# A change to a kernel

A Trainium2 kernel in raw Bass. Each change is traced through the code before it is run; then its result is given, and at the end why.

## The inputs

From the reference program:

~~~python
D_MODEL = 1024
BATCH = 1
SEQ = 1024
DEPTH = 2
DEC_BATCH = 1
DEC_SEQ = 64
PAST_LEN = 256
CHUNK = 64
Q_BLOCK = 128
N_EVEN = (DEPTH + 1) // 2
N_ODD = DEPTH // 2
HEAD_DIM = 64
H_A = 4
DK_A = HEAD_DIM
DV_A = 2 * HEAD_DIM
H_B = 8
DK_B = HEAD_DIM
H_C = D_MODEL // HEAD_DIM
C_PAST_CHUNKS = 8
C_BAND_PAST = C_PAST_CHUNKS * CHUNK
REL_CLIP = 256
D_FF = 4 * D_MODEL
NORM_EPS = 1e-6
A_QK = H_A * 2 * DK_A
A_V = H_A * DV_A
B_QK = H_B * DK_B
D_IN_EVEN = 2 * A_QK + A_V + 3 * B_QK + H_B
D_MIX = A_V + B_QK
NEG_INF = -1e30
kernel_name = 'hybrid_streaming_encoder_step'
_drawn_inputs = setup_inputs
def setup_inputs(seed: int = 0) -> dict:
    key = jax.random.key(seed)
    ks = jax.random.split(key, 32)
    def nrm(k, shape, scale=1.0):
        return scale * jax.random.normal(k, shape, jnp.float32)
    w_c = min(C_BAND_PAST, PAST_LEN)
    return {
        'x_prompt': nrm(ks[0], (BATCH, SEQ, D_MODEL)),
        'x_sample': nrm(ks[1], (DEC_BATCH, DEC_SEQ, D_MODEL)),
        'cache_a_k': nrm(ks[2], (N_EVEN, DEC_BATCH, PAST_LEN, H_A, 2 * DK_A)),
        'cache_a_v': nrm(ks[3], (N_EVEN, DEC_BATCH, PAST_LEN, H_A, DV_A)),
        'cache_b_k': nrm(ks[4], (N_EVEN, DEC_BATCH, PAST_LEN, H_B, DK_B)),
        'cache_b_v': nrm(ks[5], (N_EVEN, DEC_BATCH, PAST_LEN, H_B, DK_B)),
        'cache_b_logf': jax.nn.log_sigmoid(2.0 + nrm(ks[6], (N_EVEN, DEC_BATCH, PAST_LEN, H_B), 0.5)),
        'cache_c_k': nrm(ks[7], (N_ODD, DEC_BATCH, w_c, H_C, HEAD_DIM)),
        'cache_c_v': nrm(ks[8], (N_ODD, DEC_BATCH, w_c, H_C, HEAD_DIM)),
        'w_in_even': nrm(ks[9], (N_EVEN, D_MODEL, D_IN_EVEN), D_MODEL ** -0.5),
        'b_forget': 2.0 + nrm(ks[10], (N_EVEN, H_B), 0.1),
        'lam_q1': nrm(ks[11], (N_EVEN, DK_A), 0.1),
        'lam_k1': nrm(ks[12], (N_EVEN, DK_A), 0.1),
        'lam_q2': nrm(ks[13], (N_EVEN, DK_A), 0.1),
        'lam_k2': nrm(ks[14], (N_EVEN, DK_A), 0.1),
        'subln_g': 1.0 + nrm(ks[15], (N_EVEN, DV_A), 0.05),
        'w_out_even': nrm(ks[16], (N_EVEN, D_MIX, D_MODEL), D_MIX ** -0.5),
        'w_in_odd': nrm(ks[17], (N_ODD, D_MODEL, 3 * D_MODEL), D_MODEL ** -0.5),
        'rel_bias': nrm(ks[18], (N_ODD, H_C, 2 * REL_CLIP + 1), 0.5),
        'w_out_odd': nrm(ks[19], (N_ODD, D_MODEL, D_MODEL), D_MODEL ** -0.5),
        'g_pre_mix': 1.0 + nrm(ks[20], (DEPTH, D_MODEL), 0.05),
        'g_post_mix': 1.0 + nrm(ks[21], (DEPTH, D_MODEL), 0.05),
        'g_pre_ffn': 1.0 + nrm(ks[22], (DEPTH, D_MODEL), 0.05),
        'g_post_ffn': 1.0 + nrm(ks[23], (DEPTH, D_MODEL), 0.05),
        'w_ffn_up': nrm(ks[24], (DEPTH, D_MODEL, D_FF), D_MODEL ** -0.5),
        'w_ffn_down': nrm(ks[25], (DEPTH, D_FF, D_MODEL), D_FF ** -0.5),
    }
def setup_inputs(seed=0):
    import zlib
    import numpy as np
    out = dict(_drawn_inputs(seed))
    spreads = {}
    factors = {}
    for name, (base, spread) in spreads.items():
        noise = np.random.default_rng([zlib.crc32(name.encode()), seed]).standard_normal(out[name].shape)
        drawn = base * np.exp(spread * noise) if base else spread * noise
        out[name] = __import__('jax').numpy.asarray(drawn.astype(out[name].dtype))
    for name, factor in factors.items():
        out[name] = (out[name] * factor).astype(out[name].dtype)
    return out
~~~

## The kernel

This version passes the check below. Parts that the changes do not touch are left out, as marked.

~~~python
import concourse.bass as bass
from concourse import mybir
from contextlib import ExitStack, contextmanager
P = 128
D_MODEL, D_FF = 1024, 4096
KT_D = D_MODEL // P
N_PROMPT, N_SAMPLE, N_CACHE = 1024, 64, 256
TOK = N_PROMPT + N_SAMPLE
CHUNKS = [(0, 384), (384, 384), (768, 320)]
GROUPS = 8
FF_GROUPS = 8
KCOLS = N_PROMPT + N_CACHE + N_SAMPLE
# ... lines 13 to 52 left out
        self.att, self.g0, self.proj = att, g0, proj
        self.f, self.last, self.nxt = f, last, nxt
        self.base, self.unit, self.loaded = {}, 0, 0
        self.pace, self.order = (att, ORDER) if proj else ("last", ORDER_LAST)
    def at(self, i, name, k=0):
        v = self.base.get(name, 0) + k
        return v if self.reps == 1 else i * self.per.get(name, 0) + v
# ... lines 60 to 66 left out
def add(*counts):
# ... lines 68 to 72 left out
FROM_ONE = ("S", "ttr", "T", "tA", "tD", "pv", "oe", "oa", "ot", "ost")
def make_sections():
    out = []
    triple, quad = stage_loads(range(3)), stage_loads(range(4))
    def attention(layer, kind, g0, reps, proj):
        per = dict(qkhi=2, qklo=2, S=18, ttr=18, nm=18, ex=18, ri=9, T=10, tA=10, pv=9, oe=9,
                   bias=16 if kind == "A" else 32, vc=16, kst=16, vst=16, evD=9 * proj)
        if kind == "A":
            per.update(tD=1, cs=9, comb=9, ms=9, rs=9, on2=9, ot=9, oa=9)
        else:
            per.update(tD=10, sc=18)
        if kind == "C":
            per.update(cm=1)
        if proj:
            per = add(per, dict(D=9, whi=3, wlo=3, kc=16, ost=16), triple)
        else:
            per = add(per, dict(D=8, evA=8, whi=9, wlo=9, os0=16, os1=16, os2=16, os3=16, ohi=21, olo=21, o7h=3, o7l=3),
                      stage_loads([3]), quad, quad)
        out.append(Section("ATT", layer, reps, per, units=3 if proj else 8, att=kind, g0=g0, proj=proj))
    for layer in (0, 1):
# ... lines 93 to 99 stand in the diff
            attention(1, "C", 8, 7, True)
            attention(1, "C", 15, 1, False)
        out.append(Section("OUT", layer, 1, add(dict(D=16, evA=16, whi=8, wlo=8), quad, quad), units=8))
        for f, reps in ((0, 1), (1, FF_GROUPS - 2), (FF_GROUPS - 1, 1)):
            last = f == FF_GROUPS - 1
            nxt = 4 if not last else 3 if layer == 0 else 0
            per = add(dict(D=36, evD=36, uhi=12, um=12, uu=12, whi=4 + nxt, wlo=4 + nxt), quad, stage_loads(range(nxt)))
            out.append(Section("FF", layer, reps, per, units=8, f=f, last=last, nxt=nxt))
    base, unit, loaded = add(dict(whi=4, wlo=4), quad, {name: 1 for name in FROM_ONE}), 0, 4
    for s in out:
        s.base, s.unit, s.loaded = dict(base), unit, loaded
        unit += s.reps * s.units
        loaded += s.reps * s.per["wlo"]
        base = add(base, {name: v * s.reps for name, v in s.per.items()})
    assert base["wlo"] == unit == loaded
    return out, base, unit
# ... lines 116 to 118 left out
NORMS = {0: dict(pre=("pre_mix", 0)), 1: dict(post=("post_mix", 0), pre=("pre_ffn", 0)),
         2: dict(post=("post_ffn", 0), pre=("pre_mix", 1)), 3: dict(post=("post_mix", 1), pre=("pre_ffn", 1)),
         4: dict(post=("post_ffn", 1))}
# ... lines 122 to 124 left out
GAINS = [(which, layer) for which in ("pre_mix", "post_mix", "pre_ffn", "post_ffn") for layer in (0, 1)]
def nth_of(n, c, part):
# ... lines 127 to 145 stand in the diff
    "dve": dict(post_st=(0.9, 5.1, 8.9), post_m0=(1.75, 6.9, 9.75), post_a0=(1.8, 8.1, 9.8), post_m1=(2.75, 9.1, 10.75), post_a1=(2.8, 9.2, 10.8)),
    "pe": dict(post_stat=(0.75, 5.75, 8.75), post_bc=(2, 6.75, 9.75)),
    "pool": dict(post_load=(-2.9, -2.8, -2.7), post_pow=(1, 5.2, 9), post_store=(3.6, 9.5)),
# ... lines 149 to 152 left out
    at = [(t, c, what) for what, ticks in plan[engine].items() for c, t in enumerate(ticks)]
# ... lines 154 to 164 left out
def build_program(nc, x_in, w_in, gains_in, subg_in, bf_in, lam_in, kcache, vcache, logf_cache, alibi, rel_bias,
# ... lines 166 to 169 left out
    with ctx:
# ... lines 171 to 179 left out
        XH, XL = own("XH", [P, 8 * TOK], f32r), own("XL", [P, 8 * TOK], f32r)
# ... lines 181 to 183 left out
        ident, ones = own("ident", [P, P]), own("ones", [P, P])
# ... lines 185 to 195 left out
        XRES, _ = place("XRES", r, [P, 8 * TOK])
        U, _ = place("U", r, [P, 8 * TOK], f32r)
# ... lines 198 to 202 left out
        TS, _ = place("TS", z2, [P, 2, 384])
# ... lines 204 to 220 left out
        ZF, _ = place("ZF", f0, [8, KCOLS])
        FA, _ = place("FA", f0 + KCOLS * 4, [8, KCOLS])
        LF, f1 = place("LF", f0 + 4 * N_PROMPT * 4, [8, KCOLS])
        assert f0 + 2 * KCOLS * 4 <= r + xb + 8 * CHUNKS[0][1] * 4 and f1 <= f0 + (4 * N_PROMPT + 2 * 8 * P) * 4
        ZZ, f1 = place("ZZ", f0 + (4 * N_PROMPT + 2 * 8 * P) * 4, [8, KCOLS])
# ... lines 226 to 228 left out
        NC, _ = place("NC", f0 - KCOLS * 4, [8, KCOLS])
# ... lines 230 to 233 left out
        nc_scr = nc.dram_tensor("nc_scr", (8, KCOLS), f32).ap()
        rel_t = nc.dram_tensor("rel_scr", (16, 768), f32)
        toep_scr = nc.dram_tensor("toep_scr", (16, P, C_BAND), f32).ap()
        ps = ctx.enter_context(nc.psum_tensor("ps", [P, 8, 512], f32))
        def semaphore(name):
            return ctx.enter_context(nc.semaphore("s_" + name))
        names = ("D evA evD "
                 "ld0 ld1 ld2 whi wlo "
                 "qkhi qklo kc vc kst vst bias cm "
# ... lines 243 to 245 left out
                 "ost os0 os1 os2 os3 ohi olo o7h o7l "
                 "uhi um uu").split()
        sem = {n: semaphore(n) for n in names}
# ... lines 249 to 255 stand in the diff
                eng.wait_ge(sem[name], value)
        @contextmanager
# ... lines 258 to 263 left out
        def ct(buf, c, k, n=1):
            o, w = CHUNKS[c]
            return buf[:, 8 * o + k * w:8 * o + (k + n) * w]
        def gain(which, k):
# ... lines 268 to 292 left out
        def _(sp):
# ... lines 294 to 301 left out
            sp.dma_start(G[:, :], gains_in).then_inc(sem["gain"], 16)
            h = 4 * CHUNKS[0][1]
            for k, name in enumerate(("x0h", "xi0")):
                sp.dma_start(ct(XRES, 0, 4 * k, 4), x_in[:, k * h:(k + 1) * h]).then_inc(sem[name], 16)
                sp.dma_start(WS[k][:, :], w_in[k, :, :]).then_inc(sem[f"ld{k}"], 16)
            sp.dma_start(WS[2][:, :], w_in[2, :, :]).then_inc(sem["ld2"], 16)
            for dst, src in ((ident, ident_in), (below, below_in), (above, above_in), (subg, subg_in), (bF, bf_in)):
                sp.dma_start(dst[:, :], src).then_inc(sem["const"], 16)
            for c in (1, 2):
# ... lines 311 to 314 left out
                sp.dma_start(ct(XRES, c, 0, 8), x_in[:, 8 * o:8 * (o + w)]).then_inc(sem[f"xi{c}"], 16)
            sp.dma_start(RB0[:, :], rel_bias).then_inc(sem["rbias"], 16)
            for sec in SECTIONS:
                if sec.kind == "T0":
                    wait(sp, "uu", sec.at(None, "uu"))
                    sp.dma_start(KT[:, N_PROMPT:N_PROMPT + N_CACHE], kcache[GROUPS * sec.layer, :, :]).then_inc(sem["kc"], 16)
                    for u in range(3):
                        load_unit(sec, None, u, u, (1, 4, 4)[u] if sec.layer == 0 else 3)
                    if sec.layer == 0:
                        sp.wait_ge(sem["ps"], 3)
                        sp.dma_start(LF[:, N_PROMPT:N_PROMPT + N_CACHE], logf_cache).then_inc(sem["fl"], 16)
                        for k in range(4):
                            sp.dma_start(LQ[:, k, :], lam_in[k:k + 1, :].to_broadcast([P, 64])).then_inc(sem["fl"], 16)
                        sp.wait_ge(sem["rel"], 3)
                        sp.dma_start(rel_t.ap(), RB1[:, :]).then_inc(sem["rels"], 16)
                elif sec.kind == "ATT":
                    first = sec.g0 % GROUPS == 0
                    if first:
                        norms_over(sp, sec)
                    def bias(sec, i):
                        g = sec.g0 + i
                        wait(sp, "ttr", sec.at(i, "ttr"))
# ... lines 337 to 343 stand in the diff
                            if sec.att == "B":
                                row = bass.AP(nc_scr.tensor, (2 * (g - 4) + m) * KCOLS, [[0, P], [1, KCOLS]])
                                sp.dma_start(BIAS[:, m, :], row).then_inc(sem["bias"], 16)
                            elif sec.att == "C":
                                sp.dma_start(BIAS[:, m, 0:C_BAND], toep_scr[2 * (g - 8) + m, :, :]).then_inc(sem["bias"], 16)
                    def values(sec, i):
                        wait(sp, "pv", sec.at(i, "pv"))
                        sp.dma_start(V[:, 8:10, :], vcache[sec.g0 + i, :, :, :]).then_inc(sem["vc"], 16)
                    for i in range(sec.reps):
                        g = sec.g0 + i
                        if first and i == 0:
                            bias(sec, i)
                            values(sec, i)
                            if sec.layer == 0:
                                sp.wait_ge(sem["rels"], 16)
                                sp.dma_start(toep_scr, bass.AP(rel_t, P - 1, [[768, 16], [-1, P], [1, C_BAND]])).then_inc(sem["toep"], 16)
                                sp.dma_start(vband_out, vcache[8:16, :, :, :]).then_inc(sem["vb"], 16)
                        def heads(n, c, o0, o1):
                            t0, w = CHUNKS[c]
                            sp.wait_ge(sem["ost"], sec.at(i, "ost"))
                            sp.dma_start(ct(XL, c, o0, o1 - o0).bitcast(f32).rearrange("p (o w) -> p o w", w=w),
                                         o_scr[o0:o1, :, t0:t0 + w].rearrange("o p w -> p o w")).then_inc(sem[f"os{n}"], 16)
# ... lines 366 to 368 left out
                        wait(sp, "evD", sec.at(i, "evD"))
# ... lines 370 to 372 left out
                        if sec.proj:
                            for u in range(3):
                                load_unit(sec, i, u, u, 3)
                            sp.wait_ge(sem["qkhi"], sec.at(i, "qkhi", 2))
                            sp.wait_ge(sem["qklo"], sec.at(i, "qklo", 2))
                            sp.wait_ge(sem["kst"], sec.at(i, "kst", 16))
                            sp.dma_start(KT[:, N_PROMPT:N_PROMPT + N_CACHE], kcache[g + 1, :, :]).then_inc(sem["kc"], 16)
# ... lines 380 to 401 left out
            for k in range(0, KT_D, 2):
                sp.wait_ge(sem["ya"], k // 2 + 1)
                sp.dma_start(y_out[:, 8 * o + k * w:8 * o + (k + 2) * w], ct(ACC, 2, k, 2)).then_inc(sem["yst"], 16)
# ... lines 405 to 411 stand in the diff
                sp.wait_ge(sem[f"xst{c}"], 48 if c == 2 else 64)
        @block.gpsimd
        def _(pool):
            def lo_unit(sec, i, k, u):
                pool.wait_ge(sem["whi"], sec.pick(i, sec.loaded + k + 1, sec.per["wlo"]))
                pool.tensor_tensor(WL[u][:, :], WS[STAGE[u]][:, :], WH[u][:, :].bitcast(f32), ALU.subtract)\
                    .then_inc(sem["wlo"], 1)
            def norm(n, c, what):
                o, w = CHUNKS[c]
                cols = slice(8 * o, 8 * (o + w))
                if what == "post_load" and n in (2, 4):
                    pool.wait_ge(sem["D"], section("FF", n // 2 - 1, True).at(None, "D", 12 + (8 * (c + 1) if n == 2 else 0)))
                    pool.wait_ge(sem[f"xst{c}"], 16 * (n - 1))
                    dst = ct(XRES, c, 0, 8) if n == 2 else ct(XH, c, 0, 8).bitcast(f32)
# ... lines 426 to 431 left out
                elif what == "post_store":
                    pool.wait_ge(sem["xu"], 2 * nth_of(n, c, "post") + 2)
                    if n == 4:
                        pool.dma_start(y_out[:, cols], ct(ACC, c, 0, 8)).then_inc(sem[f"xst{c}"], 16)
                    else:
                        pool.dma_start(x_scr[n - 1][:, cols], ct(XRES, c, 0, 8)).then_inc(sem[f"xst{c}"], 16)
# ... lines 438 to 440 left out
            def sum_square(n, t):
# ... lines 442 to 446 left out
                else:
                    pool.wait_ge(sem["sum"], squares_at(n, t))
                    pool.tensor_tensor(PSO[:, o:o + w], PSO[:, o:o + w], SQ[:, t % 2, 0:w], ALU.add).then_inc(sem["sum"], 1)
            pool.memset(ones[:, :], 1.0).then_inc(sem["ones"], 1)
            pool.memset(halfpow[:, :], -0.5).then_inc(sem["ones"], 1)
            pool.wait_ge(sem["ones"], 2)
            for c in range(3):
                norm(0, c, "pre_pow")
            pool.wait_ge(sem["ps"], 3)
            pool.memset(ZZ[:, :], 0.0).then_inc(sem["zz"], 1)
            for sec in SECTIONS:
# ... lines 458 to 460 left out
                elif sec.kind == "ATT":
                    if sec.g0 % GROUPS == 0:
                        norms_over(pool, sec)
                        pool.memset(Qh[:, TOK:QCOLS].bitcast(f32), 0.0).then_inc(sem["pad"], 1)
                        pool.memset(Ql[:, TOK:QCOLS].bitcast(f32), 0.0).then_inc(sem["pad"], 1)
                        if sec.layer == 0:
                            pool.wait_ge(sem["flogf"], 2)
# ... lines 468 to 474 stand in the diff
                            pool.wait_ge(sem["ms"], sec.at(i, "ms", k + 1))
                            pool.tensor_tensor(RSO[:, q:q + 1], MS[:, q:q + 1], halfpow[:, 0:1], ALU.pow)\
                                .then_inc(sem["rs"], 1)
                        for k in range(9):
                            if sec.att == "A":
                                rstd(k)
                        if sec.proj:
                            pool.wait_ge(sem["wlo"], sec.pick(i, sec.loaded + 2, sec.per["wlo"]))
# ... lines 483 to 489 stand in the diff
                            lo_outputs(0)
                            lo_unit(sec, i, 0, 3)
# ... lines 492 to 497 left out
                elif sec.kind == "OUT":
                    n = 1 + 2 * sec.layer
                    for c, (t0, w) in enumerate(CHUNKS):
                        if c == 0:
                            pool.wait_ge(sem["S"], sec.at(None, "S"))
# ... lines 503 to 507 left out
                        pool.dma_start(ct(XRES, c, 0, 8), src[:, 8 * t0:8 * (t0 + w)]).then_inc(sem[f"xl{c}"], 16)
# ... lines 509 to 531 left out
        def _(act):
# ... lines 533 to 555 left out
                    act.wait_ge(sem["gain"], 16)
# ... lines 557 to 574 left out
            act.wait_ge(sem["ones"], 1)
# ... lines 576 to 593 left out
            act.wait_ge(sem["rbias"], 16)
            act.copy(RB1[:, 383:767], RB0[:, 129:513][:, ::-1]).then_inc(sem["rel"], 1)
            act.copy(RB1[:, 767:768], RB0[:, 128:129]).then_inc(sem["rel"], 1)
            act.copy(RB1[:, 0:383], RB0[:, 512:513].to_broadcast([16, 383])).then_inc(sem["rel"], 1)
            norm(0, 1, "pre_rb")
            norm(0, 2, "pre_rb")
            act.wait_ge(sem["const"], 80)
            for sec in SECTIONS:
                if sec.kind == "T0":
                    if sec.layer == 0:
                        hi_unit(sec, None, 0, 0, 1, sec.at(None, "D", 9))
                        act.wait_ge(sem["lamdot"], 2)
                        act.activation(LP[:, :], LP[:, :], ACT.Exp).then_inc(sem["lamexp"], 1)
                        act.wait_ge(sem["fabs"], 1)
                        act.activation(FA[:, 0:TOK], FA[:, 0:TOK], ACT.Exp, scale=-1.0).then_inc(sem["fexp"], 1)
                        act.wait_ge(sem["fexp"], 1)
                        act.activation(FA[:, 0:TOK], FA[:, 0:TOK], ACT.Ln, bias=1.0).then_inc(sem["flog"], 1)
# ... lines 611 to 614 left out
                elif sec.kind == "ATT":
                    kind = sec.att
                    if sec.g0 % GROUPS == 0:
                        norms_over(act, sec)
                        act.wait_ge(sem["lam"], 1)
                        act.wait_ge(sem["evD"], sec.base["evD"] - 2)
                        act.copy(Qh[:, 0:TOK], QT[:, :]).then_inc(sem["qkhi"], 1)
                        act.wait_ge(sem["evD"], sec.base["evD"] - 1)
                        act.wait_ge(sem["kc"], sec.base["kc"])
                        before = SECTIONS[SECTIONS.index(sec) - 1]
                        act.copy(Kh[:, :], KT[:, :]).then_inc(sem["qkhi"], 1)
# ... lines 626 to 628 left out
                    with runs(act, sec) as i:
# ... lines 630 to 632 left out
                            act.activation(PR[:, s % 2, m, 0:n], PR[:, s % 2, m, 0:n], ACT.Exp, bias=NM[:, q:q + 1],
                                           accum_out=L[:, q:q + 1]).then_inc(sem["ex"], 1)
# ... lines 635 to 641 stand in the diff
                        def empty_output(k):
                            act.wait_ge(sem["ot"], sec.at(i, "ot", k + 1))
# ... lines 644 to 648 left out
                        def output_hi(c, o):
                            n = 1 + c if c else o // 6
                            act.wait_ge(sem[f"os{n}"], sec.at(i, f"os{n}", 16))
                            act.copy(ct(XH, c, o), ct(XL, c, o).bitcast(f32)).then_inc(sem["ohi"], 1)
                        def last_output_hi(c):
                            t0, w = CHUNKS[c]
                            act.wait_ge(sem["oe"], sec.at(i, "oe", 3 * (c + 1)))
                            act.wait_ge(sem["D"], sec.at(i, "D"))
                            act.copy(ct(XH, c, 7), OT[:, t0:t0 + w]).then_inc(sem["o7h"], 1)
# ... lines 658 to 699 left out
                                    act.wait_ge(sem["S"], sec.at(i, "S", 18))
                                    act.wait_ge(sem["evD"], sec.at(i, "evD", 3))
                                    act.copy(Qh[:, 0:TOK], QT[:, :]).then_inc(sem["qkhi"], 1)
                                if s == 9:
                                    act.wait_ge(sem["evD"], sec.at(i, "evD", 6))
                                    act.wait_ge(sem["kc"], sec.at(i, "kc", 16))
                                    act.copy(Kh[:, :], KT[:, :]).then_inc(sem["qkhi"], 1)
# ... lines 707 to 741 left out
                            act.wait_ge(sem["evD"], sec.at(i, "evD", t + 1))
# ... lines 743 to 755 left out
                                act.wait_ge(sem["evD"], sec.at(i, "evD", 12 + v + 1))
# ... lines 757 to 767 left out
        def _(dve):
# ... lines 769 to 783 left out
                    dve.tensor_tensor(PSX[:, 0:w], ct(ACC, c, 0), ct(ACC, c, 1), ALU.add).then_inc(sem["ps"], 1)
# ... lines 785 to 853 left out
            def empty_qkv(c, u, bank):
                t0, w = CHUNKS[c]
                if u == 0:
                    dve.scalar_tensor_tensor(out=QT[:, t0:t0 + w], in0=bank[:, 0:w], scalar=0.125, in1=RB[:, t0:t0 + w],
                                             op0=ALU.mult, op1=ALU.mult).then_inc(sem["evD"], 1)
                elif u == 1 and c < 2:
                    dve.tensor_tensor(KT[:, t0:t0 + w], bank[:, 0:w], RB[:, t0:t0 + w], ALU.mult).then_inc(sem["evD"], 1)
# ... lines 861 to 863 left out
                        .then_inc(sem["evD"], 1)
                else:
                    dve.tensor_tensor(VT[:, t0:t0 + w], bank[:, 0:w], RB[:, t0:t0 + w], ALU.mult).then_inc(sem["evD"], 1)
            for name in ("ttr", "tD", "oe"):
                dve.nop().then_inc(sem[name], 1)
            dve.wait_ge(sem["gain"], 16)
# ... lines 870 to 886 left out
            dve.wait_ge(sem["const"], 80)
# ... lines 888 to 890 left out
            dve.tensor_scalar(subg[:, :], subg[:, :], 1.0 - LAM_INIT, None, ALU.mult).then_inc(sem["lam"], 1)
            for sec in SECTIONS:
                if sec.kind == "T0" and sec.layer == 0:
                    def empty_start(s):
                        c = s // 4
                        t0, w = CHUNKS[c]
                        scaled(0, c)
                        dve.wait_ge(sem["D"], sec.at(None, "D", s + 1))
                        if s % 4:
                            if s == 7:
                                dve.wait_ge(sem["rel"], 3)
# ... lines 902 to 915 left out
                    dve.wait_ge(sem["fl"], 80)
                    for k in range(2):
                        dve.tensor_tensor_reduce(out=LQ[:, 2 * k, :], in0=LQ[:, 2 * k, :], in1=LQ[:, 2 * k + 1, :],
                                                 scale=1.0, scalar=0.0, op0=ALU.mult, op1=ALU.add,
                                                 accum_out=LP[:, k:k + 1]).then_inc(sem["lamdot"], 1)
                    empty_start(8)
                    dve.wait_ge(sem["evG"], 3)
                    dve.tensor_scalar(ZF[:, 0:TOK], ZF[:, 0:TOK], bF[:, 0:1], None, ALU.add).then_inc(sem["fz"], 1)
                    dve.wait_ge(sem["fz"], 1)
                    dve.scalar_tensor_tensor(out=FA[:, 0:TOK], in0=ZF[:, 0:TOK], scalar=-1.0, in1=ZF[:, 0:TOK],
                                             op0=ALU.mult, op1=ALU.max).then_inc(sem["fabs"], 1)
                    low_weights(sec.loaded, 0)
                    empty_start(9)
                    dve.wait_ge(sem["lamexp"], 1)
                    dve.tensor_tensor(nlam[:, :], LP[:, 1:2], LP[:, 0:1], ALU.subtract).then_inc(sem["lam"], 1)
                    dve.wait_ge(sem["lam"], 2)
                    dve.tensor_scalar(nlam[:, :], nlam[:, :], -LAM_INIT, None, ALU.add).then_inc(sem["lam"], 1)
                    empty_start(10)
                    dve.wait_ge(sem["flog"], 1)
                    for t0, t1, to in ((0, N_PROMPT, 0), (N_PROMPT, TOK, N_PROMPT + N_CACHE)):
                        dve.scalar_tensor_tensor(out=LF[:, to:to + t1 - t0], in0=ZF[:, t0:t1], scalar=0.0, in1=FA[:, t0:t1],
                                                 op0=ALU.min, op1=ALU.subtract).then_inc(sem["flogf"], 1)
                elif sec.kind == "T0":
                    def empty_next(*steps):
                        for s in steps:
                            dve.wait_ge(sem["D"], sec.at(None, "D", s + 1))
                            scaled(2, s // 3)
                            empty_qkv(s // 3, s % 3, ps[:, s % 6, :])
                    def pieces(c, what):
                        for step in what.split():
# ... lines 946 to 957 stand in the diff
                        dve.wait_ge(sem["qkhi"], n)
                        dve.tensor_tensor(Ql[:, 0:TOK], QT[:, :], Qh[:, 0:TOK].bitcast(f32), ALU.subtract).then_inc(sem["qklo"], 1)
                    def low_keys(n):
                        dve.wait_ge(sem["qkhi"], n)
                        dve.tensor_tensor(Kl[:, :], KT[:, :], Kh[:, :].bitcast(f32), ALU.subtract).then_inc(sem["qklo"], 1)
                    if sec.g0 % GROUPS == 0:
# ... lines 964 to 983 stand in the diff
                            _, _, n, b0 = block_of(kind, sec.order[s])
                            q = 2 * (s % 2) + m
                            dve.wait_ge(sem["S"], sec.at(i, "S", 2 * s + m + 1))
                            dve.memset(hold[:, :], 0.0)
                            nb = banks_of(n)
                            dve.tensor_tensor_reduce(
                                out=PR[:, s % 2, m, 0:n].rearrange("p (b w) -> p b w", b=nb), in0=ps[:, 2 + 2 * m:2 + 2 * m + nb, 0:n // nb],
                                in1=BIAS[:, 0 if kind == "A" else m, b0:b0 + n].rearrange("p (b w) -> p b w", b=nb), scale=1.0, scalar=-3.0e38,
                                op0=ALU.add, op1=ALU.max, accum_out=M[:, q:q + 1]).then_inc(sem["ttr"], 1)
                            dve.wait_ge(sem["ttr"], sec.at(i, "ttr", 2 * s + m + 1))
                            dve.tensor_scalar(NM[:, q:q + 1], M[:, q:q + 1], -1.0, None, ALU.mult).then_inc(sem["nm"], 1)
# ... lines 995 to 1001 stand in the diff
                        def empty_output(k):
                            dve.wait_ge(sem["pv"], sec.at(i, "pv", k + 1))
                            q = 2 * (k % 2)
                            if kind != "A":
# ... lines 1006 to 1018 left out
                            dve.tensor_tensor_reduce(out=SQ[:, 0, 0:P], in0=on, in1=on, scale=1.0 / P, scalar=EPS,
                                                     op0=ALU.mult, op1=ALU.add, accum_out=MS[:, k % 2:k % 2 + 1]).then_inc(sem["ms"], 1)
                        def sums(s):
# ... lines 1022 to 1029 left out
                            else:
# ... lines 1031 to 1033 left out
                                dve.scalar_tensor_tensor(out=PR[:, s % 2, 0, 0:n], in0=PR[:, s % 2, 1, 0:n], scalar=CS[:, s % 2:s % 2 + 1],
                                                         in1=PR[:, s % 2, 0, 0:n], op0=ALU.mult, op1=ALU.add).then_inc(sem["comb"], 1)
                        def empty_dense(t):
                            u, c = t // 3, t % 3
                            dve.wait_ge(sem["D"], sec.at(i, "D", t + 1))
                            if u == 0:
                                dve.wait_ge(sem["qkhi"], sec.at(i, "qkhi", 1))
                            elif u == 1:
                                dve.wait_ge(sem["qkhi"], sec.at(i, "qkhi", 2))
# ... lines 1043 to 1051 left out
                        def low_unit(u):
# ... lines 1053 to 1055 left out
                            dve.tensor_tensor(WL[u][:, :], WS[u][:, :], WH[u][:, :].bitcast(f32), ALU.subtract).then_inc(sem["wlo"], 1)
# ... lines 1057 to 1063 left out
                        for s in range(11):
                            if s < 9:
                                wait(dve, "T", sec.at(i, "T", s if s >= 2 else 0))
                                scores(s, 0)
                                scores(s, 1)
# ... lines 1069 to 1080 stand in the diff
                                dve.wait_ge(sem["o7h"], sec.at(i, "o7h", c + 1))
                                dve.tensor_tensor(ct(XL, c, 7), OT[:, t0:t0 + w], ct(XH, c, 7).bitcast(f32), ALU.subtract)\
                                    .then_inc(sem["o7l"], 1)
                            if kind == "A" and s >= 2:
                                normed(s - 2)
                            if sec.proj and s == 8:
                                low_unit(0)
                                low_queries(sec.at(i, "qkhi", 3))
                            if sec.proj and s == 9:
                                low_unit(1)
                                low_keys(sec.at(i, "qkhi", 4))
                            if sec.proj:
                                for t in steps_in(sec.pace, s):
                                    empty_dense(t)
                elif sec.kind == "OUT":
                    dve.wait_ge(sem["sq0"], 2 * (sec.layer + 1))
                    for k in (4, 2, 1):
                        wait(dve, "red", 3 * sec.layer + (0, 2, 1, 0, 0)[k])
                        out = ct(ACC, 0, 0, k) if k > 1 else PSO[:, 0:CHUNKS[0][1]]
                        dve.tensor_tensor(out, ct(ACC, 0, 0, k), ct(ACC, 0, k, k), ALU.add).then_inc(sem["red"], 1)
# ... lines 1101 to 1104 left out
                elif sec.kind == "FF":
                    with runs(dve, sec) as i:
                        for t in range(12):
# ... lines 1108 to 1115 left out
                            dve.scalar_tensor_tensor(out=TU[:, t % 2, 0:w], in0=ps[:, t % 6, 0:w], scalar=0.0, in1=RB[:, o:o + w],
                                                     op0=ALU.max, op1=ALU.mult).then_inc(sem["evD"], 1)
                            dve.wait_ge(sem["evD"], sec.at(i, "evD", t + 1))
# ... lines 1119 to 1125 left out
                        for t in range(12):
                            c, u = t // 4, t % 4
                            w = CHUNKS[c][1]
                            for v in (2 * t, 2 * t + 1):
                                dve.wait_ge(sem["D"], sec.at(i, "D", 12 + v + 1))
                                acc = ct(ACC, c, 2 * u + v % 2)
                                if sec.f == 0:
                                    dve.tensor_copy(acc, ps[:, v % 6, 0:w]).then_inc(sem["evD"], 1)
                                else:
                                    dve.wait_ge(sem["evD"], sec.at(i, "evD", v + 1 - 24))
                                    dve.tensor_tensor(acc, ps[:, v % 6, 0:w], acc, ALU.add).then_inc(sem["evD"], 1)
# ... lines 1137 to 1144 left out
        def _(pe):
# ... lines 1146 to 1157 left out
                        pe.wait_ge(sem["ps"], nth_of(n, c, "pre") + 1)
# ... lines 1159 to 1195 left out
            pe.wait_ge(sem["ones"], 2)
            for sec in SECTIONS:
                if sec.kind == "T0":
                    if sec.layer == 0:
                        at = {(2, 12): (0, "stat"), (4, 0): (0, "bc"), (7, 0): (1, "stat"), (8, 0): (1, "bc"), (8, 12): (2, "stat"),
                              (9, 6): (2, "bc")}
                        for s in range(12):
# ... lines 1203 to 1205 left out
                            elif s >= 6:
                                pe.wait_ge(sem["evD"], 3 * ((s - 6) // 4) + (s - 6) % 4)
# ... lines 1208 to 1216 left out
                    for s in range(9 if sec.layer == 1 else 0):
                        c, u = s // 3, s % 3
                        wait(pe, "evD", sec.at(None, "evD", s - 5))
# ... lines 1220 to 1226 left out
                elif sec.kind == "ATT":
                    kind = sec.att
                    if sec.g0 % GROUPS == 0:
                        pe.wait_ge(sem["rbc"], nth_of(2 * sec.layer, 2, "pre") + 1)
                    with runs(pe, sec) as i:
                        def emptied(k):
                            wait(pe, "tA", sec.at(i, "tA", k))
                            wait(pe, "tD", sec.at(i, "tD", min(k, sec.per["tD"])))
# ... lines 1235 to 1243 stand in the diff
                            w = n // banks_of(n)
                            for b, o in enumerate(range(0, n, w)):
                                out = [ps[:, 2 + 2 * m + b, :] for m in range(2)]
# ... lines 1247 to 1261 left out
                                        ins.then_inc(sem["S"], 1)
                        def turn_values():
                            pe.wait_ge(sem["oe"], sec.at(i, "oe"))
                            pe.wait_ge(sem["oa"], sec.at(i, "oa"))
                            pe.wait_ge(sem["evD"], sec.at(i, "evD"))
                            for t in range(8):
                                pe.transpose(ps[:, 6 + t // 4, t % 4 * P:(t % 4 + 1) * P], VT[:, t * P:(t + 1) * P], ident[:, :])
                            pe.transpose(ps[0:N_SAMPLE, 1, 0:P], VT[:, N_PROMPT:TOK], ident[:, :]).then_inc(sem["T"], 1)
# ... lines 1270 to 1304 left out
                        for s in range(11):
                            p0, turn_at, p1 = slot_products(sec.pace, s)
                            for p in range(p0, p1 + 1):
# ... lines 1308 to 1321 left out
                                if sec.proj:
                                    c, u, bank = t % 3, t // 3, 7 if t == 8 else t % 2
                                    if m == 0:
                                        pe.wait_ge(sem["evD"], sec.at(i, "evD", {0: -2, 1: -1, 8: 0}.get(t, t - 1)))
                                        if t == 1:
                                            pe.wait_ge(sem["tA"], sec.at(i, "tA", 1))
                                        if c == 0:
                                            weights(sec, i, u)
                                else:
                                    c, u, bank = 0, t % 4, (0, 1, 7)[t % 3]
                                    if m == 0 and t < 3:
                                        pe.wait_ge(sem["evD"], sec.at(i, "evD"))
                                    elif m == 0:
                                        pe.wait_ge(sem["evA"], sec.at(i, "evA", t - 2))
                                    if m == 0:
                                        weights(sec, i, t)
                                    if t == 0 and m % 3 == 0:
                                        o = m // 3
                                        name = "olo" if o < 7 else "o7l"
                                        pe.wait_ge(sem[name], sec.at(i, name, o + 1 if o < 7 else 1))
                                ins = product(ps[:, bank, :], CHUNKS[c][1], c, u, 0, m, XH, KT_D, (XL, 0))
                                if m == N_MM - 1:
                                    ins.then_inc(sem["D"], 1)
                        if kind == "A":
                            turn_output(8)
                elif sec.kind == "OUT":
                    pe.wait_ge(sem["evD"], sec.at(None, "evD"))
                    for name in ("ttr", "tA", "tD"):
                        pe.wait_ge(sem[name], sec.at(None, name))
                    for t in range(16):
# ... lines 1352 to 1354 left out
                        if t == 0:
                            pe.wait_ge(sem["olo"], sec.at(None, "olo", -7))
                            pe.wait_ge(sem["o7l"], sec.at(None, "o7l", -1))
                        if t == 4:
                            pe.wait_ge(sem["olo"], sec.at(None, "olo"))
# ... lines 1360 to 1363 left out
                else:
                    with runs(pe, sec) as i:
                        for t in range(12):
# ... lines 1367 to 1369 left out
                            else:
                                pe.wait_ge(sem["evD"], sec.at(i, "evD", t - 5))
# ... lines 1372 to 1379 left out
                        for t in range(12):
# ... lines 1381 to 1385 left out
                            for v in (2 * t, 2 * t + 1):
                                pe.wait_ge(sem["evD"], sec.at(i, "evD", 7 + v))
# ... lines 1388 to 1470 left out
~~~

## The check

Each version is built for the chip and then run in the instruction-level simulator with its race detector on. The run must end, and the outputs must be finite and agree with the reference within bounds. A version can fail by a data race, a semaphore race, a deadlock, NaN or inf, wrong values, a read of memory that it has not written, or a refusal by the build. The simulator fills memory that was never written with NaN and refuses most reads of bytes that still belong to an earlier tile.

## Change 1, to the kernel above

~~~diff
--- before.py
+++ after.py
@@ -93,7 +93,8 @@
         n = 4 if layer == 0 else 3
         out.append(Section("T0", layer, 1, add(dict(D=3 * n, evD=9, whi=3, wlo=3, kc=16), triple), units=n))
         if layer == 0:
-            attention(0, "A", 0, 4, True)
+            attention(0, "A", 0, 1, True)
+            attention(0, "A", 1, 3, True)
             attention(0, "B", 4, 3, True)
             attention(0, "B", 7, 1, False)
         else:
@@ -127,19 +128,19 @@
     return [j for j in JOBS if j[2] == part].index((n, c, part))
 AFTER_OUT = {
     "act": dict(post_dg=(-7.3, 1.3, 5.5), pre_hi0=(-5.75, 2.75, 7.4), pre_sq0=(-5.25, 3.25, 7.9), pre_hi1=(-4.8, 3.7, 8.4),
-                pre_sq1=(-4.3, 4.2, 8.9), pre_dg=(-0.3, 7.35, 11.2), pre_rb=(0.8, 8.5, 11.8)),
+                pre_sq1=(-4.3, 4.2, 8.9), pre_dg=(-0.3, 7.2, 11.2), pre_rb=(0.8, 8.5, 11.8)),
     "dve": dict(post_st=(-7.6, 0.9, 5.05), post_x0=(-6.75, 2.0, 6.4), post_x1=(-5.75, 2.75, 7.4), pre_lo0=(-4.75, 3.75, 8.4),
-                pre_lo1=(-4.7, 4.95, 8.5), pre_red0=(-3.6, 6.05, 9.2), pre_red1=(-3.25, 6.1, 9.25), pre_st=(-0.4, 7.3, 10.9)),
-    "pe": dict(post_stat=(-7.75, 0.75, 5.5), post_bc=(-7, 1.75, 6.9), pre_stat=(-0.5, 7.5, 10.75), pre_bc=(0.5, 8.25, 11.5)),
-    "pool": dict(post_pow=(-7.5, 1, 4.95), post_store=(-4.9, 3.6, 8), pre_pow=(-0.4, 7.3, 10.9)),
+                pre_lo1=(-4.7, 4.95, 8.5), pre_red0=(-3.6, 6.05, 9.2), pre_red1=(-3.25, 6.1, 9.25), pre_st=(-0.4, 6.9, 10.9)),
+    "pe": dict(post_stat=(-7.75, 0.75, 5.5), post_bc=(-7, 1.75, 6.9), pre_stat=(-0.5, 7.5, 11.25), pre_bc=(0.5, 8.5, 12)),
+    "pool": dict(post_pow=(-7.5, 1, 4.95), post_store=(-4.9, 3.6, 8), pre_pow=(-0.4, 7.0, 10.9)),
 }
 AFTER_FF = {
-    "act": dict(post_dg=(1.9, 5.9, 10.9), pre_hi0=(2.5, 6.9, 12.5), pre_sq0=(2.9, 6.95, 12.9), pre_hi1=(3.5, 7.9, 13.5),
-                pre_sq1=(3.9, 8.5, 13.9), pre_dg=(7.5, 15.5, 16.3), pre_rb=(9.9, 16.1, 16.95)),
+    "act": dict(post_dg=(1.9, 5.9, 10.9), pre_hi0=(2.5, 6.9, 12.5), pre_sq0=(2.9, 6.95, 12.9), pre_hi1=(3.5, 8.1, 13.5),
+                pre_sq1=(3.9, 8.5, 13.9), pre_dg=(6.94, 12.6, 15.5), pre_rb=(9.9, 13.6, 16.1)),
     "dve": dict(post_st=(0.9, 5.1), post_x0=(2.5, 6.9), post_x1=(3.5, 7.9), pre_lo0=(4.5, 8.5), pre_lo1=(4.6, 8.6),
                 pre_red0=(6.2,), pre_red1=(6.25,), pre_st=(7.5,)),
-    "pe": dict(post_stat=(0.75, 6, 10.25), post_bc=(2, 7.25, 11.25), pre_stat=(7.75, 14.6, 15.6), pre_bc=(9.75, 15.75, 16.4)),
-    "pool": dict(post_load=(0, 4, 8), post_pow=(0.95, 4.9, 8.9), post_store=(3.95, 8.5, 14), pre_pow=(6.9, 15.5, 16.5)),
+    "pe": dict(post_stat=(0.75, 6, 10.25), post_bc=(2, 7.25, 11.25), pre_stat=(7.75, 11.75, 14.6), pre_bc=(9.5, 13.25, 15.75)),
+    "pool": dict(post_load=(0, 4, 8), post_pow=(0.95, 4.9, 8.9), post_store=(3.95, 8.5, 14), pre_pow=(6.9, 12, 15)),
 }
 AT_END = {
     "act": dict(post_dg=(1.2, 5.9, 9.2)),
@@ -249,7 +250,7 @@
         sem.update({n: semaphore(n) for n in (
             "x0h xi0 xi1 xi2 evG zz sq0 red xl0 xl1 xl2 xst0 xst1 xst2 "
             "sqo sum sqx tr ps sta st pw dg rb rbc gn ym ya yst xs xu hh hl").split()})
-        sem.update({n: semaphore(n) for n in "gain const pad ones fz fabs fexp flog fl flogf fscan fst lamdot lamexp lam rbias rel rels toep vb".split()})
+        sem.update({n: semaphore(n) for n in "gain const pad ones fz fabs fexp flog fl flogf fscan fst fnc lamdot lamexp lam rbias rel rels toep vb".split()})
         block = ctx.enter_context(nc.Block())
         def wait(eng, name, value):
             if not isinstance(value, int) or value > 0:
@@ -337,7 +338,7 @@
                         if sec.att == "A":
                             sp.dma_start(BIAS[:, 0, 0:1024], alibi[g, :, :]).then_inc(sem["bias"], 16)
                         if sec.att == "B":
-                            sp.wait_ge(sem["fst"], 48)
+                            sp.wait_ge(sem["fnc"], 16)
                         if sec.att == "C":
                             sp.wait_ge(sem["toep"], 16)
                         for m in range(2):
@@ -405,7 +406,8 @@
             sp.wait_ge(sem["yst"], 64)
             for name in ("kst", "vst", "ost"):
                 sp.wait_ge(sem[name], TOTALS[name])
-            sp.wait_ge(sem["fst"], 48)
+            sp.wait_ge(sem["fst"], 32)
+            sp.wait_ge(sem["fnc"], 16)
             sp.wait_ge(sem["toep"], 16)
             sp.wait_ge(sem["vb"], 16)
             for c in range(3):
@@ -468,7 +470,7 @@
                             pool.dma_start(logf_out[:, 0:N_PROMPT], LF[:, 0:N_PROMPT]).then_inc(sem["fst"], 16)
                             pool.dma_start(logf_out[:, N_PROMPT:TOK], LF[:, N_PROMPT + N_CACHE:]).then_inc(sem["fst"], 16)
                             pool.wait_ge(sem["fscan"], 2)
-                            pool.dma_start(nc_scr, NC[:, :]).then_inc(sem["fst"], 16)
+                            pool.dma_start(nc_scr, NC[:, :]).then_inc(sem["fnc"], 16)
                     with runs(pool, sec) as i:
                         def rstd(k):
                             q = k % 2
@@ -483,7 +485,9 @@
                             lo_unit(sec, i, 2, 2)
                         else:
                             def lo_outputs(c):
-                                for o in range(7):
+                                if c == 0:
+                                    pool.wait_ge(sem["olo"], sec.at(i, "olo", 3))
+                                for o in range(0 if c else 3, 7):
                                     pool.wait_ge(sem["ohi"], sec.at(i, "ohi", 7 * c + o + 1))
                                     pool.tensor_tensor(ct(XL, c, o), ct(XL, c, o).bitcast(f32), ct(XH, c, o).bitcast(f32), ALU.subtract)\
                                         .then_inc(sem["olo"], 1)
@@ -635,7 +639,8 @@
                         def empty_turned(k):
                             act.wait_ge(sem["T"], sec.at(i, "T", k + 2))
                             if k == 0:
-                                act.wait_ge(sem["fst"], 48)
+                                act.wait_ge(sem["fscan"], 2)
+                                act.wait_ge(sem["fst"], 32)
                             for dst, src in turned(kind, sec.order[k], 0):
                                 ins = act.copy(dst, src)
                             ins.then_inc(sem["tA"], 1)
@@ -946,12 +951,14 @@
                             norm(2, c, step)
                     pieces(2, "post_st")
                     empty_next(0, 1)
+                    pieces(1, "pre_red0 pre_red1")
                     pieces(2, "post_x0")
+                    pieces(1, "pre_st")
                     empty_next(2)
-                    pieces(2, "post_x1 pre_lo0 pre_lo1")
-                    pieces(1, "pre_red0 pre_red1 pre_st")
-                    pieces(2, "pre_red0 pre_red1 pre_st")
-                    empty_next(3, 4, 5, 6, 7)
+                    pieces(2, "post_x1 pre_lo0 pre_lo1 pre_red0 pre_red1")
+                    empty_next(3)
+                    pieces(2, "pre_st")
+                    empty_next(4, 5, 6, 7)
                 elif sec.kind == "ATT":
                     kind = sec.att
                     def low_queries(n):
@@ -964,20 +971,15 @@
                         norms_over(dve, sec)
                         if sec.layer == 0:
                             dve.wait_ge(sem["lam"], 3)
+                        low_queries(sec.base.get("qkhi", 0) + 1)
+                        low_keys(sec.base.get("qkhi", 0) + 2)
                         dve.wait_ge(sem["D"], sec.base["D"])
                         empty_qkv(2, 2, ps[:, 2 if sec.layer else 5, :])
-                        low_queries(sec.base.get("qkhi", 0) + 1)
-                        low_keys(sec.base.get("qkhi", 0) + 2)
                         if sec.layer:
                             low_weights(sec.loaded - 3, 0)
                         low_weights(sec.loaded - 2, 1)
                         low_weights(sec.loaded - 1, 2)
                         if sec.layer == 0:
-                            dve.wait_ge(sem["flogf"], 2)
-                            dve.wait_ge(sem["zz"], 1)
-                            for t0, t1 in ((0, N_PROMPT), (N_PROMPT, KCOLS)):
-                                dve.tensor_tensor_scan(NC[:, t0:t1], ZZ[:, t0:t1], LF[:, t0:t1], 0.0, ALU.add, ALU.subtract)\
-                                    .then_inc(sem["fscan"], 1)
                             dve.wait_ge(sem["rels"], 16)
                     with runs(dve, sec) as i:
                         def scores(s, m):
@@ -995,7 +997,7 @@
                         def empty_turned(k):
                             dve.wait_ge(sem["T"], sec.at(i, "T", k + 2))
                             if k == 0:
-                                dve.wait_ge(sem["fst"], 48)
+                                dve.wait_ge(sem["fst"], 32)
                             for dst, src in turned(kind, sec.order[k], 1):
                                 ins = dve.tensor_copy(dst, src)
                             ins.then_inc(sem["tD"], 1)
@@ -1069,12 +1071,22 @@
                             if s == 0:
                                 dve.wait_ge(sem["T"], sec.at(i, "T", 1))
                                 dve.tensor_copy(V[:, 4:8, :].rearrange("p t q -> p (t q)"), ps[:, 7, :]).then_inc(sem["tD"], 1)
+                                for o in () if sec.proj else range(3):
+                                    dve.wait_ge(sem["ohi"], sec.at(i, "ohi", o + 1))
+                                    dve.tensor_tensor(ct(XL, 0, o), ct(XL, 0, o).bitcast(f32), ct(XH, 0, o).bitcast(f32), ALU.subtract)\
+                                        .then_inc(sem["olo"], 1)
                             if s >= 2:
                                 empty_output(s - 2)
                             if 1 <= s <= 9 and kind != "A":
                                 empty_turned(s - 1)
                             if s < 9:
                                 sums(s)
+                            if sec.g0 == 0 and s == 0:
+                                dve.wait_ge(sem["flogf"], 2)
+                                dve.wait_ge(sem["zz"], 1)
+                                for t0, t1 in ((0, N_PROMPT), (N_PROMPT, KCOLS)):
+                                    dve.tensor_tensor_scan(NC[:, t0:t1], ZZ[:, t0:t1], LF[:, t0:t1], 0.0, ALU.add, ALU.subtract)\
+                                        .then_inc(sem["fscan"], 1)
                             if not sec.proj and s in (4, 7, 10):
                                 c = (s - 4) // 3
                                 t0, w = CHUNKS[c]
@@ -1235,9 +1247,11 @@
                         def scores(s):
                             q0, k0, n, _ = block_of(kind, sec.order[s])
                             wait(pe, "ttr", sec.at(i, "ttr", 2 * s))
-                            emptied(s)
+                            if s >= 2:
+                                emptied(s)
                             if s == 0:
                                 pe.wait_ge(sem["qklo"], sec.at(i, "qklo", 2))
+                                pe.wait_ge(sem["evD"], sec.at(i, "evD"))
                             if sec.order[s] == SAMPLE:
                                 pe.wait_ge(sem["pad"], 2 * (sec.layer + 1))
                             half = [slice(0, 64), slice(64, P)]
~~~

### Trace

1. Hunks in order.
 - make_sections: section A (g0 0, reps 4) becomes (0, 1) and (1, 3).
 - AFTER_OUT and AFTER_FF: new ticks for pre_dg, pre_hi1, pre_rb, pre_st, pre_stat, pre_bc and pre_pow.
 - Semaphore `fnc` is added. The third `fst` increment (nc_scr store) moves to it; bias B, the tail, ACT and DVE change their waits.
 - lo_outputs: Pool does o = 3..6 for chunk 0, after `olo` 3. DVE does o = 0..2 at s == 0 of the non-proj section.
 - T0 of layer 1: DVE pieces are reordered.
 - ATT start: low_queries and low_keys precede empty_qkv(2, 2). The scans move into slot 0 of g0 == 0.
 - PE scores: emptied(s) only for s >= 2; at s == 0 a wait on `evD` is added.

2. Section split. `per` is unchanged and the base loop adds `v * s.reps`, so bases after 1 + 3 reps equal those after 4. With reps 1, `at` returns base + k. Of the two A sections, `first` and `g0 % GROUPS == 0` hold only for g0 0. An equal-kind boundary with other reps already exists at B 4..6 and 7. The helper that finds the next section is left out. The counts close by `base = add(base, {name: v * s.reps ...})`.

3. `fst` and `fnc`. `fst` gets 16 + 16 = 32 from the two logf_out stores; `fnc` gets 16 from nc_scr. The waits are 32 and 16, both full totals, so neither is met by a mixture of DMAs. Bias B reads nc_scr after `sp.wait_ge(sem["fnc"], 16)`, the full completion the Trainium skill's DMA page asks for.

4. Does the later scan meet other writers? It reads LF and ZZ and writes NC. LF begins at f0 + 16384 bytes. ZF and FA occupy f0 to f0 + 10752, and ZZ starts at f0 + 24576. The printed shape of PR uses (2, 2, up to 1024), so 16384 bytes at f0 is a natural place, with the turned probabilities behind. ACT writes turned data first in empty_turned(0), and there `act.wait_ge(sem["fscan"], 2)` and `fst` 32 stand. Both readers of LF, the scan and the stores, are therefore finished.
 NC lies 1344 × 4 bytes before f0, the size of one BIAS row set. Kind A writes only `BIAS[:, 0, 0:1024]`, and kind B waits for `fnc`. The placement lines are left out, so exact aliasing cannot be added up. On that reading, the store's read of NC is closed by SP's `fnc` wait.

5. scores(0) now precedes DVE's `flogf` wait. Could its PR write hit ZF or FA while flogf still reads them? scores waits for `S`; PE's scores(0) waits for `qklo` 2, whose increment is the completion of low_keys, queued on DVE after the flogf instructions. The Trainium skill gives DVE's queue as strict FIFO, and this chain brings a completion back through PE. The write follows the reads.

6. Does the moved scan lock anything? At s = 0 DVE does scores(0, 0), scores(0, 1), the V copy, sums(0), then waits `flogf` 2 and `zz` 1. Pool does ZZ before the section loop, after `ps` 3. Pool itself waits `fscan` 2 before `runs`; its pads come before that, so the sample block is not starved. The work of DVE up to the scan needs unit lows from DVE itself, not Pool's loop. ACT's empty_turned(0) waits `T` 2, which already needs DVE's slot-0 sums for kind A. No cycle.

7. low_queries first. ACT copies Qh after evD base - 2 (7 of 9) and Kh after base - 1 (8 of 9), neither needing the ninth. Hence DVE gets qkhi 1 and 2 before empty_qkv(2, 2). VT and bank 5 (2 in layer 1) are now emptied after `qklo`. Scores use banks 2 to 5, so `qklo` alone would let PE overwrite that bank. The new `pe.wait_ge(sem["evD"], sec.at(i, "evD"))` closes it, as evD base includes the ninth. In later reps it asks for evD of earlier reps only.
 Ql and Kl may be written while the last T0 product runs. Their placement is left out; Qh and Kh were already written in that window.

8. emptied(0) and emptied(1) gone. emptied(0) asked for all turnings of the previous rep; the PV products of block 8 need those copies and sit earlier in PE's order. emptied(1) added the V copies: turn_values uses banks 6, 7 and 1, while scores(1) writes 2 to 5, so no overlap there. Could the first turning of probabilities overwrite bank 6 or 7 before V is copied? DVE's copy of bank 7 precedes sums(0), on which kind A's turning depends. For ACT's copy of bank 6 the waits of the turning function are left out. Bank 1 has `pe.wait_ge(sem["tA"], sec.at(i, "tA", 1))` at t == 1 in proj sections. What is printed shows no conflict.

9. Shared `olo`. DVE raises 1, 2, 3; Pool waits `olo` 3 and then makes 4..21. Total 21 matches `olo=21`. PE's o + 1 names one increment each. Columns of XL differ. DVE waits `ohi` 1..3 inside slot 0: ACT must issue those copies without needing DVE's slot 1. ACT's slot lines are left out; output_hi itself waits only for os0. DVE's tensor_tensor on SBUF operands is legal.

10. Ticks in AFTER_FF. post_load at 0, 4, 8 follows `D` 12 + 8(c+1), so tick 0 is chunk 0 finished and T0 step s covers ticks 8 + s to 9 + s. DVE: post_st c2 (PE 10.25), empties 0 and 1 (D at 9, 10), reds c1, post_x0 c2 (PE bc 11.25), pre_st c1. PE pre_stat c1 at 11.75 needs those reds, which follow post_st c2 and ACT's squares of c1 at 6.95 and 8.5, and of `D` need 2 only: met. bc c1 13.25 needs ACT 12.6, Pool 12, DVE pre_st c1: met. Reds c2 follow empty(2) and need ACT's 13.9, which follows pre_rb c1 at 13.6 and PE 13.25; PE has no wait for this section's own `evD` before step 6. Step 6 needs evD 1, step 7 evD 2, step 8 evD 3; empties 0..2 precede. pre_stat c2 at 14.6 and pre_st c2 after empty(3) are met likewise; bc 15.75 and rb 16.1 precede empty(6).
 ACT's pre_dg c0 at 6.94 blocks until PE 7.75, which from ACT needs nothing later than post_dg c1 at 5.9. Order of jobs (post 0, post 1, pre 0, post 2, pre 1, pre 2) agrees on all four engines.

11. Ticks in AFTER_OUT. `olo` waits at t == 0 and t == 4 suggest c1 ends at tick 0, c2 at 4, and FF step t at 4 + t. bc c1 at 8.5 falls in step 4, whose emptying needs rb c1 after D at 9; bc c2 at 12 is the start of step 8. DVE's pre_st c2 at 10.9 waits for PE 11.25, step 7, which needs evD 2. No cycle; the order post 0, pre 0, post 1, post 2, pre 1, pre 2 is kept everywhere.

12. Weighing. No printed line yields a fault. The riskiest new access is PE's scores(0) into the bank that empty_qkv(2, 2) still reads, closed by the added `evD` wait. Left open by unseen lines: ACT's slot order around `ohi`, and the turning of block 0. The forecast is a pass; a deadlock on `ohi` or a PSUM race would be the likeliest surprises.

Verdict before the run: it passes the check (chance of passing: 81 in 100).

### Result

The version failed with a data race.

~~~text
PsumBankConflict: PSUM bank conflict (core 0): PE WRITE(ps) and the earlier Activation READ(ps) both use PSUM bank 1, partitions 0-31, and nothing orders them: the earlier instruction is Activation instruction #334 and engine PE is only synchronized with Activation instructions through #331.
Prior Instruction I-2109 : ACT TensorCopy wait:S[s_T]>=72 out=[dt.float32@V_95_set+1280:[[1408, 64], [1, 128]]] in=[dt.float32@ps_set+512:[[4096, 64], [1, 128]]] 
Current Instruction I-9723 :  PE Matmult wait:S[s_wlo]>=27 out=[dt.float32@ps_set+512:[[4096, 128], [1, 384]]] in=[dt.float32r@XH_49_set:[[8704, 128], [1, 384]], dt.float32r@WH1_52_set:[[1024, 128], [1, 128]]] start_tensor_calc=True stop_tensor_calc=False tile_size=(128, 128) tile_position=(0, 0) 
~~~

## Trying a fix

PE's matmul may write bank 1 while ACT's copy #334 of the 64 sample value rows still reads it; PE is ordered only after ACT's #331. `wait:S[s_T]>=72` is 1 + 7 × 10 + 1, so g is 7, the section with `proj` False. Its product t = 1 takes bank 1 from `(0, 1, 7)[t % 3]` and waits only `evD` and its weights. The deleted `emptied(1)`, in `scores(1)`, used to bring `tA` 1 and `tD` 1 first. The `if s >= 2:` line set the fault off; step 8 saw the `tA` wait of the proj branch only. The repair must order t = 1 after `tA` 1, and t = 2, in bank 7, after DVE's value copy, `tD` 1. Waiting at the products leaves scores(1) as early as the change wants.

~~~diff
--- before.py
+++ after.py
@@ -1346,4 +1346,7 @@
                                     if m == 0 and t < 3:
                                         pe.wait_ge(sem["evD"], sec.at(i, "evD"))
+                                        if t:
+                                            name = ("tA", "tD")[t - 1]
+                                            pe.wait_ge(sem[name], sec.at(i, name, 1))
                                     elif m == 0:
                                         pe.wait_ge(sem["evA"], sec.at(i, "evA", t - 2))
~~~

The first `tA` of the section likely completes ACT's value copies, as the proj branch assumes, and the first `tD` completes DVE's copy of bank 7. Both copies need only `T` 1 and work of slot 0, and neither follows the new `ohi` waits, so no cycle is expected. No count changes. The remaining risk is a second fault later in g = 7 or in layer 1: the split `olo` work, the new ticks, or another order that `emptied(1)` carried. Chance of passing: 82 in 100.

The patched version passed the check.

The run confirms that the two waits clear the reported race and lock nothing; the patched version was not run on a chip. It cures the fault and keeps the early scores. No run tested the `tD` wait alone, so the statement that the repair must add an order for t = 2 is stronger than the evidence. PE's printed `olo` waits at t = 0 name increments 1 to 3, which DVE makes after its bank 7 copy on its own in-order queue, so the `tD` wait may be redundant. Section C, g0 15, takes the same mended branch.

## Why change 1 failed

The deciding rule is in the Trainium skill's PSUM page: two engines on one bank and quadrant must be ordered, or the chip may raise `PSUM_COLLISION` and give wrong reads; an early write would also replace the values themselves. Before the change, PE's own queue supplied that order: `emptied(1)` stood in `scores(1)`, ahead of these products. The table that places the products in slots is left out, so this position is inferred from the earlier pass and the reported race. The branch's `evD` count is unchanged by this section, so it says nothing about ACT's copy.

The trace in hindsight. Step 8 went wrong. It saw that `emptied(1)` stood for the V copies and that bank 1 was the place to look, then closed it with the wait of the proj sections. The `else` branch just below was not traced; its bank list `(0, 1, 7)` and its `evD` wait are printed, and no printed wait there names `tA`.

The remark about scores writing banks 2 to 5 tested only the scores, although the removed wait also covered later products on PE's queue. The bank 7 argument named kind A's turning, while both non-proj sections are B and C. Step 12's "No printed line yields a fault" is therefore false. Section C, g0 15, took the same branch without the wait, so it likely had the same fault; the failing run stopped before it, and the patched version mends both.

The other counts recheck: `fst` 32, `fnc` 16, `olo` 21. Step 4's size match for NC and BIAS was a guess, not a proof.

To carry over. When a wait on an in-order queue is removed or made conditional, list every later access on that queue to the memory it guarded, in each branch of the section kinds, and find the remaining wait, or chain of waits, that orders each conflicting one.
